# A change to a kernel

A Trainium2 kernel in raw Bass. Each change is traced through the code before it is run; then its result is given, and at the end why.

## The inputs

From the reference program:

~~~python
D_MODEL = 1024
BATCH = 1
SEQ = 256
DEPTH = 2
N_MEM = 256
HEAD_DIM = 64
MIX_WIDTH = D_MODEL
MEM_HEADS = 4
MEM_WIDTH = MEM_HEADS * HEAD_DIM
MAIN_WIDTH = MIX_WIDTH - MEM_WIDTH
SB_HEADS = MAIN_WIDTH // HEAD_DIM
CONV_WIDTH = 3
D_FF = -(-8 * D_MODEL // (3 * 256)) * 256
N_A_LAYERS = DEPTH // 2
N_B_LAYERS = DEPTH - N_A_LAYERS
BLOCK_Q = 128
EPS = 1e-6
CHUNK = 64
N_META = 16
Q_BLOCK = 128
N_MIXERS = 3
NEG_INF = -1e30
REL_BUCKETS = 32
REL_MAX_DIST = 128
REL_HEADS = 16
D_FF_2 = 2816
A_HEADS = 8
A_HD = 64
A_VD = 2 * A_HD
B_HEADS = 16
B_Q_RANK = 256
B_KV_RANK = 256
B_VD = 64
IDX_HEADS = 8
IDX_DIM = 64
TOPK_MAX = 256
C_Q_HEADS = 16
C_KV_HEADS = 2
C_GROUP = C_Q_HEADS // C_KV_HEADS
C_HD = 64
WINDOW = 128
WINDOW_CHUNKS = -(-WINDOW // CHUNK)
C_BEHIND = WINDOW_CHUNKS * CHUNK
_drawn_inputs = setup_inputs
def setup_inputs(seed=0):
    out = dict(first_inputs(seed))
    for name, value in second_inputs(seed + 1).items():
        if name != "x":
            out[name + "_2"] = value
    return out
def setup_inputs(seed=0):
    import zlib
    import numpy as np
    out = dict(_drawn_inputs(seed))
    spreads = {}
    factors = {'kv_norm': 2.742, 'mem_norm': 5.979, 'b_q_norm_2': 8.0}
    for name, (base, spread) in spreads.items():
        noise = np.random.default_rng([zlib.crc32(name.encode()), seed]).standard_normal(out[name].shape)
        drawn = base * np.exp(spread * noise) if base else spread * noise
        out[name] = __import__('jax').numpy.asarray(drawn.astype(out[name].dtype))
    for name, factor in factors.items():
        out[name] = (out[name] * factor).astype(out[name].dtype)
    return out
~~~

## The kernel

This version passes the check below. Parts that the changes do not touch are left out, as marked.

~~~python
from contextlib import ExitStack
import numpy as np
import concourse.bass as bass
from concourse import mybir
F32 = mybir.dt.float32
F32R = mybir.dt.float32r
ACT = mybir.ActivationFunctionType
ALU = mybir.AluOpType
AX = mybir.AxisListType
P = 128
D = 1024
KT = D // P
SEQ = 256
META = 16
TOK = META + SEQ
REAL = slice(META, TOK)
ALL = slice(0, TOK)
F = 2816
FT = F // P
HD = 64
MAIN = 768
MT = MAIN // P
MEM = 256
EPS = 1e-6
HEADS = 16
NEG = -1e30
TAKEN = -3e38
TOPK = 64
SLOT = 3 * KT * P
SPAN = 2 * TOK - 1
KEYS_A = META + P
QA, QB = slice(META, META + P), slice(META + P, TOK)
# ... lines 33 to 38 stand in the diff
           (-2, -2, 2), (-1, -1, 1), (0, 0, 0), (1, 1, 17), (2, 2, 18), (3, 3, 19), (4, 4, 20), (5, 5, 21),
           (6, 6, 22), (7, 7, 23), (8, 11, 24), (12, 15, 25), (16, 22, 26), (23, 31, 27), (32, 45, 28),
           (46, 63, 29), (64, 90, 30), (91, 271, 31)]
G_MIX, G_KV, G_MEM, G_FFN, G_FINAL, G_FFN1, G_LNMIX, G_FFN2 = 0, 16, 24, 32, 48, 56, 72, 88
G_FIRST = G_FFN
G_CONV, G_LATENT, G_BQ = 104, 122, 126
G_REBASE = P
class Stage:
    def __init__(self, name, count, dmas, size):
        self.name, self.count, self.dmas, self.size, self.first = name, count, dmas, size, None
class Chunks:
    def __init__(self, stages):
        self.stages, self.at, self.landed = stages, [], []
        total = [0, 0]
        for st in stages:
            st.first = len(self.at)
            for i in range(st.count):
                g = len(self.at)
                total[g % 2] += 16 * st.dmas if g > 1 else 0
                self.at.append((st, i))
                self.landed.append(total[g % 2])
def plan():
    triple = KT * P * 3
    names = [("mem0", 2, 3, triple), ("conv", MT, 3, triple), ("wo0", 4, 2, 2 * KT * P),
             ("up0", FT, 1, 2 * KT * P), ("down0", KT, 1, F),
             ("mem1", 2, 3, triple), ("stick", MT, 3, triple), ("wo1", 4, 2, 2 * KT * P),
             ("up1", FT, 1, 2 * KT * P), ("down1", KT, 1, F),
             ("up2", FT, 1, 2 * KT * P), ("down2", KT, 1, F),
             ("diff", 8, 3, triple), ("wo2", 4, 2, 2 * KT * P),
             ("up3", FT, 1, 2 * KT * P), ("down3", KT, 1, F),
# ... lines 69 to 73 left out
def two_blocks(nc, A, out):
    st, chunks = plan()
    ctx = ExitStack()
    def sb(name, shape, dt=F32, where=ctx):
        return where.enter_context(nc.sbuf_tensor(name, shape, dt))
    def sem(name):
        return ctx.enter_context(nc.semaphore(name))
    with ctx:
# ... lines 82 to 99 left out
        with ExitStack() as one:
            mg_hi, mg_lo = sb("mg_hi", [P, KT, MEM], F32R, one), sb("mg_lo", [P, KT, MEM], F32R, one)
            kv_hi, kv_lo = sb("kv_hi", [P, KT, SEQ], F32R, one), sb("kv_lo", [P, KT, SEQ], F32R, one)
            rstd_m = sb("rstd_m", [P, MEM], F32, one)
            with ExitStack() as ph:
                act1_both = sb("act1_both", [P, 2, FT, SEQ], F32R, ph)
                pair1 = sb("pair1", [P, 2, 2, SEQ], F32, ph)
                gate1, up1 = pair1[:, 0, :, :], pair1[:, 1, :, :]
            with ExitStack() as ph:
                xin, memin = sb("xin", [P, 2, D], F32, ph), sb("memin", [P, 2, D], F32, ph)
                metain = sb("metain", [META, D], F32, ph)
                vecs, vecs2 = sb("vecs", [P, P], F32, ph), sb("vecs2", [4, P], F32, ph)
            with ExitStack() as ph:
                qkv = sb("qkv", [P, 2, 3, SEQ], F32, ph)
                cu, cy = sb("cu", [P, 2, SEQ + 2], F32, ph), sb("cy", [P, 2, SEQ], F32, ph)
                vn, pm, ptm = sb("vn", [P, 2, P], F32, ph), sb("pm", [P, 4, MEM], F32, ph), sb("ptm", [P, 2, 2 * SEQ], F32, ph)
                nm1, sm1, rs1 = (sb(n, [P, 4], F32, ph) for n in ("nm1", "sm1", "rs1"))
                zm, sl = (sb(n, [P, 2, 384], F32, ph) for n in ("zm", "sl"))
                spl_hi, spl_lo = (sb(n, [P, 2, 384], F32R, ph) for n in ("spl_hi", "spl_lo"))
                tri_r, ones_r = (sb(n, [P, P], F32R, ph) for n in ("tri_r", "ones_r"))
                causal = sb("causal", [P, 384], F32, ph)
                row_sq = sb("row_sq", [P, 2, D], F32, ph)
                row_sums, row_sum = sb("row_sums", [P, 2, 2], F32, ph), sb("row_sum", [P, 2], F32, ph)
                diag = sb("diag", [P, 2, 2, P], F32, ph)
                rbT, brow = sb("rbT", [HEADS, 32], F32, ph), sb("brow", [HEADS, SPAN], F32, ph)
        bias = sb("bias", [P, HEADS, LOG])
        with ExitStack() as ph:
            act2_both = sb("act2_both", [P, 2, FT, TOK], F32R, ph)
            pair2 = sb("pair2", [P, 2, 2, TOK], F32, ph)
# ... lines 129 to 138 stand in the diff
        with ExitStack() as ph:
            kk = sb("kk", [P, 2, TOK], F32, ph)
            kk_hi, kk_lo = sb("kk_hi", [P, 2, TOK], F32R, ph), sb("kk_lo", [P, 2, TOK], F32R, ph)
            cq_hi, cq_lo = sb("cq_hi", [P, 2, SEQ], F32R, ph), sb("cq_lo", [P, 2, SEQ], F32R, ph)
            kid, wi, top = sb("kid", [P, TOK], F32, ph), sb("wi", [P, 2, 8], F32, ph), sb("top", [P, 2, 8], F32, ph)
            rel, score, vb = sb("rel", [P, 2, LOGB], F32, ph), sb("score", [P, LOGB], F32, ph), sb("vb", [P, 3, D], F32, ph)
            lq, rq = sb("lq", [P, 4], F32, ph), sb("rq", [P, 2, 4], F32, ph)
            bpt0, pair_rows = sb("bpt0", [P, SEQ], F32, ph), sb("pair_rows", [2 * META, 2], F32, ph)
            with ExitStack() as sub:
                ck, cks = (sb(n, [P, 2, TOK], F32, sub) for n in ("ck", "cks"))
                qi = sb("qi", [P, 4, SEQ], F32, sub)
                cq, cqs = (sb(n, [P, 2, SEQ], F32, sub) for n in ("cq", "cqs"))
                kd, kds, rck = (sb(n, [P, TOK], F32, sub) for n in ("kd", "kds", "rck"))
                rcq, rkd = sq[:, 0, :], sq[:, 1, :]
                wiT = sb("wiT", [8, SEQ], F32, sub)
                ckn = sb("ckn", [P, 2, TOK], F32, sub)
                ckn_hi, ckn_lo = (sb(n, [P, 2, META + TOK], F32R, sub) for n in ("ckn_hi", "ckn_lo"))
            with ExitStack() as sub:
                qs = sb("qs", [P, 2, 4, SEQ], F32, sub)
                bl = sb("bl", [P, 3, LOGB, 2], F32, sub)
                bnm, bsm, brs = (sb(n, [P, 2, 2, 2], F32, sub) for n in ("bnm", "bsm", "brs"))
                bpt = sb("bpt", [P, 2, 384], F32, sub)
        ot = bias[:, 0:5, :].rearrange("p h c -> p (h c)")[:, 0:2 * D].rearrange("p (t n) -> p t n", n=D)
        gated_sq, gated_ssq = gate1, up1[:, 0, :]
        meta_sq, meta_ssq = up1[:, 1, 0:KT * META], up1[:, 1, KT * META:KT * META + META]
        final_rstd, input_ssq = sq[:, 0, :], sq[:, 1, :]
        bank = ctx.enter_context(nc.psum_tensor("bank", [P, 8, 512], F32))
        scratch = nc.dram_tensor("bias_rows", [HEADS, SPAN], F32, kind="Internal").ap()
        skewed = nc.dram_tensor("bias_copies", [P, HEADS, SPAN], F32, kind="Internal").ap()
# ... lines 168 to 200 left out
        a_sq, a_sums, a_rms, a_qk, a_vt, a_v = (sem(n) for n in ("a_sq", "a_sums", "a_rms", "a_qk", "a_vt", "a_v"))
        a_logits, a_max, a_exp, a_pd, a_turned, a_pt = (sem(n) for n in ("a_logits", "a_max", "a_exp", "a_pd", "a_turned", "a_pt"))
        a_o, a_osq, a_osum, a_orms, a_oy = (sem(n) for n in ("a_o", "a_osq", "a_osum", "a_orms", "a_oy"))
# ... lines 204 to 212 left out
        padded, a_sq_hi, a_sq_lo = sem("padded"), sem("a_sq_hi"), sem("a_sq_lo")
# ... lines 214 to 309 left out
        def _(sp):
# ... lines 311 to 339 left out
            def pack_squares(c):
                sp.wait_ge(b_sq, rows_squared(c))
                for e, rows in enumerate((slice(0, HD), slice(HD, P))):
                    for piece, source in ((1, rows), (3, slice(HD - rows.start, P - rows.start))):
                        sp.dma_start(qs[rows, c % 2, piece, :], qs[source, c % 2, 2 * e, :]).then_inc(b_rows, 16)
# ... lines 345 to 392 left out
            def load_bias(i):
                for col, q0, rows in ((COL_A, META, P), (COL_B, META + P, P), (COL_M, 0, META)):
                    windows = bass.AP(skewed.tensor, TOK - 1 - q0, [[HEADS * SPAN - 1, rows], [SPAN, HEADS], [1, width(col)]])
                    sp.dma_start(bias[0:rows, bass.ds(2 * i, 2), col], windows[:, bass.ds(2 * i, 2), :]).then_inc(bias_in, 16)
# ... lines 397 to 440 left out
        def _(gp):
            steps = [0]
            def settle(ins):
                steps[0] += 1
                ins.then_inc(g_step, 1)
                gp.wait_ge(g_step, steps[0])
            def split(g, a, b):
                slot, t = g % 2, slice(a, b)
                gp.wait_ge(head_ready, g + 1)
                return gp.tensor_tensor(w_lo[slot][:, t], raw[slot][:, t], w_hi[slot][:, t].bitcast(F32), ALU.subtract)
# ... lines 451 to 500 left out
            def split_uv():
                gp.wait_ge(uv_hi_ready, 1)
                gp.tensor_tensor(uv_lo[:, :, :, :], uv[:, :, :, :], uv_hi[:, :, :, :].bitcast(F32), ALU.subtract).then_inc(uv_ready, 1)
# ... lines 504 to 520 left out
            gp.tensor_tensor(w_lo[1][:, n:2 * n], raw[1][:, n:2 * n], w_hi[1][:, n:2 * n].bitcast(F32),
                             ALU.subtract).then_inc(second_rest[1], 1)
# ... lines 523 to 531 left out
            def feed_forward(f):
                with gp.Fori(0, FT // 2) as i:
                    for s in range(2):
# ... lines 535 to 540 left out
                        gp.tensor_tensor(tile(f.lo, c, f.act_cols), up, tile(f.hi, c, f.act_cols).bitcast(F32),
                                         ALU.subtract).then_inc(act_ready, 1)
# ... lines 543 to 549 left out
            def split_chunks(layer):
                for c in SHARED[layer]:
                    g = st[f"mem{layer}"].first + c
                    gp.wait_ge(rest_ready, g)
                    if layer and c >= 4:
                        t = slice(0, KT * P)
                        gp.wait_ge(stick_head, c - 3)
                        gp.tensor_tensor(w_lo[g % 2][:, t], raw[g % 2][:, t], w_hi[g % 2][:, t].bitcast(F32), ALU.subtract)
                        split(g, KT * P, place(g)[0].size).then_inc(rest_ready, 1)
                    else:
                        split(g, 0, place(g)[0].size).then_inc(rest_ready, 1)
            split_chunks(0)
            sums(2)
            gp.wait_ge(rows_stored, 16)
            feed_forward(ffns[0])
            gp.wait_ge(weights_used, st["mem1"].first)
            gp.tensor_copy(tri_r[:, :], tri[:, :])
            gp.tensor_copy(ones_r[:, :], ones[:, :]).then_inc(stick_consts, 1)
            settle(gp.memset(causal[:, :], 0.0))
            gp.affine_select(out=causal[:, 0:SEQ], in_=causal[:, 0:SEQ], compare_op=ALU.is_gt, fill=NEG, base=0,
                             pattern=[[1, SEQ]], channel_multiplier=-1)
            gp.affine_select(out=causal[:, SEQ:384], in_=causal[:, SEQ:384], compare_op=ALU.is_gt, fill=NEG, base=0,
                             pattern=[[1, P]], channel_multiplier=-1).then_inc(stick_consts, 1)
            split_chunks(1)
            gp.wait_ge(y_ready, 2 * KT)
            gp.memset(bias[:, :, COL_M], 0.0).then_inc(bias_cleared, 1)
            sums(4)
            feed_forward(ffns[1])
            g, n = st["up2"].first + 2, KT * P
            gp.wait_ge(rest_ready, g)
            split(g, n, 3 * n // 2)
            gp.wait_ge(gate_rest, ffns[2].acts + 3)
            split(g, 3 * n // 2, 2 * n).then_inc(rest_ready, 1)
# ... lines 583 to 590 stand in the diff
                split(g, n, 2 * n)
                gp.wait_ge(tile_rest, first_tiles(st["diff"], c))
                split(g, 2 * n, 3 * n).then_inc(rest_ready, 1)
            g = st["wo2"].first + 1
            gp.wait_ge(tile_head, 5)
            gp.tensor_tensor(w_lo[g % 2][:, 0:n], raw[g % 2][:, 0:n], w_hi[g % 2][:, 0:n].bitcast(F32), ALU.subtract).then_inc(wo2_tile, 1)
            sums(8)
            feed_forward(ffns[3])
            for r in range(2):
                gp.dma_start(uv[:, r, :, :], A["b_w_uv_2"][0][:, r * P:(r + 1) * P, :].rearrange("h p n -> p h n")).then_inc(uv_in, 16)
            feed_forward(ffns[4])
            gp.wait_ge(weights_used, st["win"].first + 1)
            gp.memset(bpt0[:, :], 0.0)
            gp.memset(vb[:, 0, :], 0.0).then_inc(padded, 1)
            def add_squares(c):
                gp.wait_ge(drained, st["uq"].first + c + 1)
                gp.tensor_tensor(qs[:, c % 2, 0:4:2, :], qs[:, c % 2, 0:4:2, :], qs[:, c % 2, 1:4:2, :], ALU.add).then_inc(b_sq, 1)
            def add_rows(c):
                gp.wait_ge(b_rows, 64 * (c - PACK_FROM + 1))
                gp.tensor_tensor(qs[:, c % 2, 1, :], qs[:, c % 2, 1, :], qs[:, c % 2, 3, :], ALU.add).then_inc(b_sq, 1)
            for c in range(2):
                add_squares(c)
                if c == 0:
                    gp.wait_ge(rest_ready, st["uq"].first + 2)
                    split(st["uq"].first + 2, 0, st["uq"].size).then_inc(rest_ready, 1)
            gp.wait_ge(i_low_keys, 1)
            gp.wait_ge(i_kk, 2)
            gp.tensor_tensor(kk_lo[:, :, :], kk[:, :, :], kk_hi[:, :, :].bitcast(F32), ALU.subtract).then_inc(i_low_keys, 1)
            gp.wait_ge(i_mask, 1)
# ... lines 620 to 636 left out
        def _(act):
            steps = [0]
            def settle(ins):
                steps[0] += 1
                ins.then_inc(a_step, 1)
                act.wait_ge(a_step, steps[0])
# ... lines 643 to 794 left out
            def diff_mixer():
# ... lines 796 to 802 left out
                    act.wait_ge(a_oy, b + 1)
                    act.activation(y_hi[:, b, :], oy[:, :], ACT.Copy).then_inc(y_hi_ready, 1)
                def output_tile_head(q, signal):
                    g, t = first + 9, slice(q * KT * P, (q + 1) * KT * P)
                    act.wait_ge(landed[g % 2], chunks.landed[g])
                    act.wait_ge(weights_used, g - 1)
                    act.activation(w_hi[g % 2][:, t], raw[g % 2][:, t], ACT.Copy).then_inc(signal, 1)
                def squares(i):
                    act.wait_ge(parts_read, 2 * mixer_order(st["diff"], i) + 2)
                    if i:
                        act.wait_ge(a_sq_lo, i)
                        act.wait_ge(a_sums, i)
                    act.activation(asq[:, :, :], aqkv[:, i % 2, 0:2, :], ACT.Square).then_inc(a_sq, 1)
                tiles = tuple(enumerate((COL_A, COL_B, COL_M)))
                def exponentials(some):
                    for t, c in some:
                        for m in range(2):
                            ins = act.activation(al[:, m, c], al[:, m, c], ACT.Exp, bias=anm[:, t, m:m + 1], accum_out=asm[:, t, m:m + 1])
                    return ins
                for i in range(10):
                    h, b = i - 1, i - 2
                    if 0 <= h < 8:
                        act.wait_ge(a_sums, h + 1)
                        settle(act.activation(qk_norms, qk_norms, ACT.Ln, bias=eps[:, 0:1], scale=1.0 / HD))
                        act.activation(qk_norms, qk_norms, ACT.Exp, scale=-0.5).then_inc(a_rms, 1)
                    if i == 8:
                        output_tile_head(0, tile_head)
                    elif b > 0:
                        head_of_output(b - 1)
                    if 1 <= i < 7:
# ... lines 833 to 840 stand in the diff
                    if 1 <= i < 7:
                        tiles_head(i + 1, slice(KT * P, 3 * KT * P), head_ready)
                    if i == 7:
                        squares(7)
                    if h == 7:
                        act.wait_ge(a_max, 8)
                        exponentials(tiles[0:1])
                    if b >= 0:
                        act.wait_ge(a_o, b + 1)
                        act.activation(osq[:, :], bank[:, 5, 0:TOK], ACT.Square).then_inc(a_osq, 1)
                    if h == 7:
                        act.wait_ge(a_max, 9)
                        exponentials(tiles[1:]).then_inc(a_exp, 1)
                    if 0 <= h < 8:
# ... lines 855 to 862 stand in the diff
                        act.activation(asq_hi[:, :, :], asq[:, :, :], ACT.Copy).then_inc(a_sq_hi, 1)
                    if 0 <= h < 7:
                        act.wait_ge(a_max, h + 1)
                        exponentials(tiles).then_inc(a_exp, 1)
                    if b >= 0:
                        act.wait_ge(a_osum, b + 1)
                        settle(act.activation(oln[:, :], bank[:, 3, 0:TOK], ACT.Ln, bias=eps[:, 0:1], scale=1.0 / P))
                        act.activation(oln[:, :], oln[:, :], ACT.Exp, scale=-0.5).then_inc(a_orms, 1)
                    if i == 6:
                        split_ahead(first + 6)
                    if i == 8:
                        tile_ahead(st["wo2"])
                head_of_output(7)
            def values(n):
                act.wait_ge(i_vb, n + 1)
                if n == 0:
                    act.wait_ge(padded, 2)
                    act.wait_ge(rows_paired, 1)
                k, half = width(KEY_TILES[n // 2]), n % 2
                if n < 2:
                    for e in range(2):
                        heads = bank[0:2 * META, VALUE_BANKS[n], :].rearrange("p (h e n) -> p h e n", e=2, n=HD)[:, :, e, :]
                        to = vb[0:2 * META, 0, half * 512:(half + 1) * 512].rearrange("p (h e n) -> p h e n", e=2, n=HD)[:, :, e, :]
                        ins = act.activation(to, heads, ACT.Copy, scale=pair_rows[:, e:e + 1])
                    ins.then_inc(i_vb_out, 1)
                    return
                act.activation(vb[0:k, n // 2, half * 512:(half + 1) * 512], bank[0:k, VALUE_BANKS[n], :], ACT.Copy).then_inc(i_vb_out, 1)
            def index():
                win, uqi = st["win"].first, st["uqi"].first
# ... lines 892 to 1125 left out
        def _(v):
            steps = [0]
            def settle(ins):
                steps[0] += 1
                ins.then_inc(v_step, 1)
                v.wait_ge(v_step, steps[0])
            def split(stage, pair, s):
# ... lines 1133 to 1138 left out
                v.tensor_tensor(w_lo[slot][:, 0:n], raw[slot][:, 0:n], w_hi[slot][:, 0:n].bitcast(F32), ALU.subtract).then_inc(rest_ready, 1)
            def split_gate(ups, pair, s):
                slot = (ups.first + s) % 2
                v.wait_ge(gate_head, ups.acts + 2 * pair + s + 1)
                v.tensor_tensor(w_lo[slot][:, GATE], raw[slot][:, GATE], w_hi[slot][:, GATE].bitcast(F32), ALU.subtract).then_inc(gate_rest, 1)
            def split_up(ups, pair, s):
                slot = (ups.first + s) % 2
                v.wait_ge(head_ready, ups.first + 2 * pair + s + 1)
                v.tensor_tensor(w_lo[slot][:, UP], raw[slot][:, UP], w_hi[slot][:, UP].bitcast(F32), ALU.subtract).then_inc(rest_ready, 1)
# ... lines 1148 to 1150 left out
            def prepare(e, d, s, src):
                if prep_targets[e]:
                    v.wait_ge(xg_hi_ready, xg_first[e] + (d // 2 * 2 + 2 if e < 2 else d + 1))
                for t, (hi, lo, gain, cols) in enumerate(prep_targets[e]):
                    ins = v.scalar_tensor_tensor(out=tile(lo, d, cols), in0=src, scalar=column(gains, gain + d),
                                                 in1=tile(hi, d, cols).bitcast(F32), op0=ALU.mult, op1=ALU.subtract)
                    if t == len(prep_targets[e]) - 1:
                        ins.then_inc(xg_ready, 1)
            def tile_ahead(n):
                slot = (outs[n][0].first + 2) % 2
                v.wait_ge(tile_head, (3, 4, 6, 7)[n])
                v.tensor_tensor(w_lo[slot][:, AHEAD], raw[slot][:, 0:KT * P], w_hi[slot][:, AHEAD].bitcast(F32),
                                ALU.subtract).then_inc(tile_rest, 1)
            def first_tile_of(g):
                t = slice(0, KT * P)
                v.wait_ge(diff_head, g - st["diff"].first - 1)
                v.tensor_tensor(w_lo[g % 2][:, t], raw[g % 2][:, t], w_hi[g % 2][:, t].bitcast(F32), ALU.subtract).then_inc(tile_rest, 1)
# ... lines 1168 to 1171 left out
            def split_first_tile(g):
                v.wait_ge(tile_head, g + 1)
                v.tensor_tensor(w_lo[g][:, first_tile], raw[g][:, first_tile], w_hi[g][:, first_tile].bitcast(F32),
                                ALU.subtract).then_inc(tile_rest, 1)
# ... lines 1176 to 1189 left out
            v.tensor_tensor(w_lo[0][:, second_tile_of], raw[0][:, second_tile_of], w_hi[0][:, second_tile_of].bitcast(F32),
                            ALU.subtract).then_inc(second_rest[0], 1)
# ... lines 1192 to 1214 left out
            def lambda_ends():
                v.wait_ge(lam_exp, 1)
                settle(v.tensor_tensor(lam[:, :], edots[:, 0:1], edots[:, 1:2], ALU.subtract))
# ... lines 1218 to 1240 left out
            def stick_chain(u, take):
# ... lines 1242 to 1251 left out
                v.tensor_tensor(spl_lo[:, :, :], soft_tail, spl_hi[:, :, :].bitcast(F32), ALU.subtract).then_inc(s_soft_lo, 1)
                take(1)
                v.wait_ge(s_tails, u + 1)
                v.tensor_tensor(zm[:, :, :], zm[:, :, :], bank[:, 6:8, 0:384], ALU.subtract).then_inc(s_loga, 1)
                take(2)
            def pair_end(y_n, d):
                v.wait_ge(y_hi_ready, y_n + 1)
                v.tensor_tensor(y_lo[:, d, REAL], bank[:, 3, 0:SEQ], y_hi[:, d, REAL].bitcast(F32), ALU.subtract).then_inc(y_ready, 1)
# ... lines 1260 to 1268 left out
            def first_mixers(layer, e):
# ... lines 1270 to 1274 left out
                def take_part(u, p):
                    if u < 2:
                        factor, scale = (rstd_m[:, :], None) if p < 2 else (rstd[:, REAL], HD ** -0.5)
                        take(m, u, p, qkv[:, u % 2, (1, 2, 0)[p], :], bank[:, p, 0:SEQ], factor, scale)
                    elif u < 2 + MT:
                        take(main, u - 2, p, qkv[:, u % 2, p, :], bank[:, p, 0:SEQ], rstd[:, REAL])
                take_part(0, 0)
                take_part(0, 1)
# ... lines 1283 to 1286 left out
                take_part(0, 2)
                if not layer:
                    copy_others()
                for c in range(2 + MT):
                    def next_part(p):
                        take_part(c + 1, p)
# ... lines 1293 to 1299 left out
                        if not layer:
                            (other_inputs if c == 0 else lambda_ends)()
                        pair_end(y0 + c, 6 + c)
                    elif layer:
                        stick_chain(c - 2, next_part)
                        if c == MT + 1:
                            tile_ahead(1)
                        pair_end(y0 + c, c - 2)
                    else:
                        v.wait_ge(drained, m.first + c + 1)
                        convolve(c - 2)
                        next_part(0)
                        split_next()
                        next_part(1)
                        v.wait_ge(y_hi_ready, y0 + c + 1)
                        v.tensor_tensor(y_lo[:, c - 2, REAL], cy[:, c % 2, :], y_hi[:, c - 2, REAL].bitcast(F32), ALU.subtract).then_inc(y_ready, 1)
                        next_part(2)
                if not layer:
                    tile_ahead(0)
            def diff_mixer():
                stage = st["diff"]
                tiles = tuple(enumerate((COL_A, COL_B, COL_M)))
                v.wait_ge(rstd_ready, 8)
                v.wait_ge(bias_ready, 1)
                def scale_queries_and_keys(h):
                    v.wait_ge(a_rms, h + 1)
                    for m in range(2):
                        ins = v.scalar_tensor_tensor(out=aqkv[:, h % 2, m, :], in0=aqkv[:, h % 2, m, :], scalar=small[:, 1 + m:2 + m],
                                                     in1=qk_norms[:, m, :], op0=ALU.mult, op1=ALU.mult)
                    ins.then_inc(a_qk, 1)
# ... lines 1330 to 1335 stand in the diff
                        if i < 8:
# ... lines 1337 to 1347 stand in the diff
                        elif h == 6:
                            v.wait_ge(rest_ready, stage.first + h + 2)
                            split_ahead(stage.first + h)
                        v.wait_ge(a_logits, h + 1)
                        for some in (tiles[0:1], tiles[1:]) if h == 7 else (tiles,):
                            cols = slice(some[0][1].start, some[-1][1].stop)
                            settle(v.tensor_tensor(al[:, :, cols], bank[:, 6:8, cols], bias[:, h:HEADS:8, cols], ALU.add))
                            for t, c in some:
                                ins = v.tensor_reduce(anm[:, t, :], al[:, :, c], AX.X, ALU.max, negate=True)
                            ins.then_inc(a_max, 1)
                        if h == 7:
                            rest_of_output(b - 1)
# ... lines 1360 to 1373 stand in the diff
                        for t, c in tiles:
                            ins = v.tensor_scalar(apd[:, c], al[:, 1, c], ars[:, t, 1:2], None, ALU.mult)
                        settle(ins)
                        for t, c in tiles:
                            ins = v.scalar_tensor_tensor(out=apd[:, c], in0=al[:, 0, c], scalar=ars[:, t, 0:1], in1=apd[:, c],
                                                         op0=ALU.mult, op1=ALU.add)
                        ins.then_inc(a_pd, 1)
                    if i == 7:
                        scale_queries_and_keys(7)
                    take_part(2)
                    if i == 9:
                        tile_ahead(2)
                    if b >= 0:
                        v.wait_ge(a_orms, b + 1)
                        v.wait_ge(y_ready, 2 * KT + b)
                        v.scalar_tensor_tensor(out=oy[:, :], in0=bank[:, 5, 0:TOK], scalar=small[:, 0:1], in1=oln[:, :],
                                               op0=ALU.mult, op1=ALU.mult).then_inc(a_oy, 1)
                rest_of_output(7)
            def index():
                win, uqi, uq = st["win"].first, st["uqi"].first, st["uq"].first
                v.wait_ge(rstd_ready, 11)
                v.wait_ge(i_cq_raw, 1)
                v.tensor_tensor(cq[:, :, :], bank[:, 3:5, 0:SEQ], across(rstd[:, REAL], 2), ALU.mult).then_inc(drained, 1)
                v.wait_ge(weights_used, win + 1)
                v.scalar_tensor_tensor(out=wiT[:, :], in0=bank[0:8, 5, REAL], scalar=8 ** -0.5, in1=rstd[0:8, REAL],
                                       op0=ALU.mult, op1=ALU.mult).then_inc(i_w, 1)
                for rows in (0, 32):
                    v.tensor_tensor(kd[rows:rows + 32, :], bank[HD + rows:HD + rows + 32, 5, 0:TOK], rstd[0:32, :], ALU.mult)
                v.tensor_tensor(kd[HD:P, :], bank[HD:P, 5, 0:TOK], rstd[HD:P, :], ALU.mult).then_inc(i_kid, 1)
# ... lines 1403 to 1409 left out
                v.tensor_tensor(cq_lo[:, :, :], cq[:, :, :], cq_hi[:, :, :].bitcast(F32), ALU.subtract).then_inc(i_cq_ready, 1)
# ... lines 1411 to 1426 left out
                for e in range(2):
                    t = slice(e, 2 * META, 2)
                    v.tensor_tensor(ckn_lo[:, :, t], ckn[:, :, 0:META], ckn_hi[:, :, t].bitcast(F32), ALU.subtract)
                t = slice(2 * META, META + TOK)
                v.tensor_tensor(ckn_lo[:, :, t], ckn[:, :, REAL], ckn_hi[:, :, t].bitcast(F32), ALU.subtract).then_inc(i_low_keys, 1)
# ... lines 1432 to 1453 left out
            def pick_mixer():
# ... lines 1455 to 1458 left out
                def low_queries(c):
                    hi, lo = late_queries(c)
                    v.wait_ge(drained, first + c + 1)
                    v.tensor_tensor(lo, banks[:, :, P:SEQ], hi.bitcast(F32), ALU.subtract).then_inc(b_q_lo, 1)
# ... lines 1463 to 1483 left out
                for i in range(1, 12):
# ... lines 1485 to 1488 left out
                    if i >= 4:
                        v.wait_ge(y_hi_ready, 3 * KT + i - 3)
                        v.tensor_tensor(y_lo[:, i - 4, REAL], bank[:, 2, HD:HD + SEQ], y_hi[:, i - 4, REAL].bitcast(F32),
                                        ALU.subtract).then_inc(y_ready, 1)
# ... lines 1493 to 1505 left out
            def second_tile(n):
# ... lines 1507 to 1509 left out
                v.tensor_tensor(w_lo[g % 2][:, t], raw[g % 2][:, t], w_hi[g % 2][:, t].bitcast(F32), ALU.subtract).then_inc(rest_ready, 1)
# ... lines 1511 to 1538 left out
            def feed_forward(f, before_last=None):
# ... lines 1540 to 1558 left out
                def split_halves():
                    slot, half = downs.first % 2, F // 2
                    for q, (there, count, signal) in enumerate(((half_head, f.n + 1, half_rest), (head_ready, downs.first + 1, rest_ready))):
                        t = slice(q * half, (q + 1) * half)
                        v.wait_ge(there, count)
                        v.tensor_tensor(w_lo[slot][:, t], raw[slot][:, t], w_hi[slot][:, t].bitcast(F32), ALU.subtract).then_inc(signal, 1)
# ... lines 1565 to 1606 left out
                if e == 5:
                    v.wait_ge(meta_hi, 1)
                    for d in range(KT):
                        v.scalar_tensor_tensor(out=xg_lo[:, d, 0:META], in0=x[:, d, 0:META], scalar=column(gains, G_FFN1 + d),
                                               in1=xg_hi[:, d, 0:META].bitcast(F32), op0=ALU.mult, op1=ALU.subtract)
# ... lines 1612 to 1654 left out
        def _(pe):
# ... lines 1656 to 1692 left out
            def turn(to, src, rows=P):
                return pe.transpose(out=to, in_=src, identity=ident[0:rows, 0:rows])
            pe.wait_ge(ident_ready, 1)
            def fill(n):
                for _ in range(n):
                    turn(bank[:, 6, 0:P], ident[:, :])
            fill(13)
            def turn_inputs(n, src):
                for t in range(2):
                    ins = turn(input_tile(n)[:, t * P:(t + 1) * P], src[:, t, n % KT * P:(n % KT + 1) * P])
                if n % 2:
                    ins.then_inc(turned, 1)
            for half in range(2):
# ... lines 1706 to 1708 left out
                if half == 0:
                    fill(2)
                    pe.wait_ge(vec_first, 48)
                    turn(bank[:, 7, 0:G_FIRST], vecs[0:G_FIRST, :], G_FIRST).then_inc(vecs_turned, 1)
# ... lines 1713 to 1727 left out
            def other_inputs():
                pe.wait_ge(vec_in, 16 * 14)
                pe.wait_ge(x_copied, 2)
                turn(bank[:, 6, 0:P], vecs[:, :])
                turn(bank[:, 6, P:P + 3], vecs2[0:3, :], 3).then_inc(vecs_turned, 1)
                pe.wait_ge(meta_in, 16)
                for d in range(KT):
                    ins = turn(bank[:, 5, d * META:(d + 1) * META], metain[:, d * P:(d + 1) * P], META)
# ... lines 1736 to 1738 left out
            def turn_values(g, q):
                pe.wait_ge(drained, g + 1)
                for t in range(2):
                    ins = turn(bank[:, 6, t * P:(t + 1) * P], qkv[:, q, 2, t * P:(t + 1) * P])
                ins.then_inc(v_turned, 1)
            def mem_steps(u, g, q, mixer, y_n):
# ... lines 1745 to 1751 left out
                def turn_probs():
                    pe.wait_ge(m_probs, u + 1)
                    pe.wait_ge(v_ready, attends("mem", u) + 1)
                    for e in range(2):
                        for t in range(2):
                            for k in range(2):
                                ins = turn(bank[:, 6 + e, k * SEQ + t * P:k * SEQ + (t + 1) * P],
# ... lines 1759 to 1890 left out
                            early(layer, p, range(EARLY if p == 2 else EARLY + 1))
                        if u == 0 and layer and p == 0:
                            stats(e)
                        if u == 0 and not layer:
                            (x_turned, lambda: row_stats(1), other_inputs)[p]()
                        if steps[p + 1] and (u, p) != (1, 1):
                            steps[p + 1]()
                    if u < 2:
                        steps = mem_steps(2 * layer + u, g, u % 2, mixer_order(m, u), n)
                    else:
                        steps = stick_steps(u - 2, g, u % 2, mixer_order(main, u - 2), n) if layer and u < 2 + MT else [None] * 4
            def diff_steps(h):
                q = h % 2
                def sums():
                    if h:
                        pe.wait_ge(a_max, h)
                    else:
                        pe.wait_ge(padded, 1)
                    if h == 7:
                        pe.wait_ge(a_sq, 8)
                        for m in range(2):
                            ins = mm(bank[:, 6 + m, 0:TOK], lhsT=halves[:, :], rhs=asq[:, m, :], start=True, stop=True)
                        ins.then_inc(a_sums, 1)
                        return
                    pe.wait_ge(a_sq_lo, h + 1)
                    for m in range(2):
                        mm(bank[:, 6 + m, 0:TOK], lhsT=halves_r[:, :], rhs=asq_hi[:, m, :], start=True, stop=False)
                        ins = mm(bank[:, 6 + m, 0:TOK], lhsT=halves_r[:, :], rhs=asq_lo[:, m, :], start=False, stop=True)
                    ins.then_inc(a_sums, 1)
# ... lines 1920 to 1926 stand in the diff
                def logits():
                    pe.wait_ge(a_qk, h + 1)
                    for col, queries in ((COL_A, QA), (COL_B, QB), (COL_M, slice(0, P))):
                        for m in range(2):
                            ins = mm(bank[:, 6 + m, col], lhsT=aqkv[half(m), q, 0, queries], rhs=aqkv[half(m), q, 1, 0:width(col)],
                                     start=True, stop=True)
# ... lines 1933 to 1954 stand in the diff
                return sums, turn_values, logits, turn_probs, outputs, out_sums
            def diff_mixer():
                stage, steps = st["diff"], [diff_steps(h) for h in range(8)]
                for i in range(8):
                    def part(p, tiles=range(KT)):
                        mixer_part(stage, i, p, xg, ALL, operand(7) if i == 0 and p == 0 else None, tiles)
                        if i == 0 and p == 0:
                            stats(7)
                    sums, turn_values, logits, _, _, _ = steps[i - 1] if i else [None] * 6
                    _, _, _, turn_probs, outputs, out_sums = steps[i - 2] if i > 1 else [None] * 6
                    for step in (lambda: part(0), sums, lambda: part(1), turn_probs,
                                 lambda: part(2, range(4)), logits, turn_values, outputs, lambda: part(2, range(4, KT)), out_sums):
                        if step:
                            step()
                sums, turn_values, logits, turn_probs, outputs, out_sums = steps[7]
                early(2, 0, range(5))
                sums()
                early(2, 1, range(5))
                steps[6][3]()
                logits()
                turn_values()
                steps[6][4]()
                early(2, 2, range(5))
                steps[6][5]()
                for p in range(3):
                    early(2, p, range(5, EARLY))
                early(2, 3, range(4))
                turn_probs()
                early(2, 3, range(4, EARLY))
# ... lines 1984 to 1990 left out
            def index():
# ... lines 1992 to 2008 left out
                for t in range(2):
                    ins = turn(bank[:, 7, t * 8:(t + 1) * 8], wiT[:, t * P:(t + 1) * P], 8)
# ... lines 2011 to 2074 left out
            def pick_steps(c):
# ... lines 2076 to 2115 left out
                def turn_probs():
# ... lines 2117 to 2121 left out
                    for e in range(2):
                        for i, a in enumerate((META, KEYS_A + META, KEYS_A + META + P)):
                            turn(bank[:, 5 + e, i * P:(i + 1) * P], bl[:, c % 3, a:a + P, e])
                    for i, a in enumerate((0, KEYS_A)):
                        ins = turn(bank[0:2 * META, 7, i * P:(i + 1) * P], bl[:, c % 3, a:a + META, :].rearrange("p m e -> p (m e)"))
# ... lines 2127 to 2358 left out
            def output(n):
                for i, d in enumerate(range(KT - LAST, KT) if n else range(KT - LAST)):
                    pe.wait_ge(drained, ffns[5].downs.first + d + 1)
                    for t in range(2):
                        ins = turn(turned_output(n, t)[:, i * P:(i + 1) * P], x[:, d, META + t * P:META + (t + 1) * P])
# ... lines 2364 to 2379 left out
~~~

## The check

Each version is built for the chip and then run in the instruction-level simulator with its race detector on. The run must end, and the outputs must be finite and agree with the reference within bounds. A version can fail by a data race, a semaphore race, a deadlock, NaN or inf, wrong values, a read of memory that it has not written, or a refusal by the build. The simulator fills memory that was never written with NaN and refuses most reads of bytes that still belong to an earlier tile.

## Change 1, to the kernel above

~~~diff
--- before.py
+++ after.py
@@ -33,6 +33,7 @@
 COL_A, COL_B, COL_M = slice(0, KEYS_A), slice(KEYS_A, KEYS_A + TOK), slice(KEYS_A + TOK, KEYS_A + TOK + META)
 LOG = KEYS_A + TOK + META
 LOGB = KEYS_A + TOK
+STACK = [slice(32 * r, 32 * r + META) for r in range(3)]
 KEY_TILES = (slice(0, META), QA, QB)
 BUCKETS = [(-271, -91, 15), (-90, -64, 14), (-63, -46, 13), (-45, -32, 12), (-31, -23, 11), (-22, -16, 10),
            (-15, -12, 9), (-11, -8, 8), (-7, -7, 7), (-6, -6, 6), (-5, -5, 5), (-4, -4, 4), (-3, -3, 3),
@@ -129,10 +130,10 @@
             gate2, up2 = pair2[:, 0, :, :], pair2[:, 1, :, :]
         with ExitStack() as ph:
             aqkv = sb("aqkv", [P, 2, 3, TOK], F32, ph)
-            asq, avn = sb("asq", [P, 2, TOK], F32, ph), sb("avn", [P, 3, P], F32, ph)
+            asq, avn = sb("asq", [P, 2, TOK], F32, ph), sb("avn", [P, 2, P], F32, ph)
             al, apd = sb("al", [P, 2, LOG], F32, ph), sb("apd", [P, LOG], F32, ph)
             anm, asm, ars = (sb(n, [P, 3, 2], F32, ph) for n in ("anm", "asm", "ars"))
-            apt, apt0 = sb("apt", [P, 384], F32, ph), sb("apt0", [P, TOK], F32, ph)
+            apt, apt0, avn0 = sb("apt", [P, 384], F32, ph), sb("apt0", [P, TOK], F32R, ph), sb("avn0", [P, P], F32R, ph)
             osq, oln, oy = (sb(n, [P, TOK], F32, ph) for n in ("osq", "oln", "oy"))
             asq_hi, asq_lo = (sb(n, [P, 2, TOK], F32R, ph) for n in ("asq_hi", "asq_lo"))
             halves_r = sb("halves_r", [P, P], F32R, ph)
@@ -583,8 +584,9 @@
             feed_forward(ffns[2])
             gp.wait_ge(weights_used, st["diff"].first)
             gp.tensor_copy(halves_r[:, :], halves[:, :])
-            gp.memset(apt0[:, :], 0.0)
-            gp.memset(avn[:, 0, :], 0.0).then_inc(padded, 1)
+            settle(gp.memset(apt[:, 0:TOK], 0.0))
+            gp.tensor_copy(apt0[:, :], apt[:, 0:TOK])
+            gp.tensor_copy(avn0[:, :], apt[:, 0:P]).then_inc(padded, 1)
             for c in range(2, 8):
                 g, n = st["diff"].first + c, KT * P
                 gp.wait_ge(rest_ready, g)
@@ -833,8 +835,9 @@
                         tiles_head(i + 1, slice(0, KT * P), diff_head)
                     if b >= 0:
                         act.wait_ge(a_turned, b + 1)
-                        act.activation(apt[:, :], bank[:, 3, 0:384], ACT.Copy)
-                        act.activation(apt0[0:META, :], bank[0:META, 4, 0:TOK], ACT.Copy).then_inc(a_pt, 1)
+                        act.activation(apt0[STACK[0], :], bank[0:META, 4, 0:TOK], ACT.Copy).then_inc(a_pt, 1)
+                        act.activation(apt0[STACK[2], :], bank[0:META, 4, 0:TOK], ACT.Copy)
+                        act.activation(apt[:, :], bank[:, 3, 0:384], ACT.Copy).then_inc(a_pt, 1)
                     if i == 8:
                         head_of_output(b - 1)
                         output_tile_head(1, head_ready)
@@ -855,8 +858,9 @@
                         act.wait_ge(a_vt, h + 1)
                         if not h:
                             act.wait_ge(padded, 1)
-                        act.activation(avn[0:META, 0, :], bank[0:META, 4, 0:P], ACT.Copy)
-                        act.activation(avn[:, 1:3, :], bank[:, 4, P:3 * P].rearrange("p (a b) -> p a b", b=P), ACT.Copy).then_inc(a_v, 1)
+                        for rows in STACK[0:2]:
+                            act.activation(avn0[rows, :], bank[0:META, 4, 0:P], ACT.Copy)
+                        act.activation(avn[:, :, :], bank[:, 4, P:3 * P].rearrange("p (a b) -> p a b", b=P), ACT.Copy).then_inc(a_v, 1)
                     if i < 7:
                         squares(i)
                         act.wait_ge(a_sq, i + 1)
@@ -1330,6 +1334,12 @@
                 def rest_of_output(b):
                     v.wait_ge(y_hi_ready, 2 * KT + b + 1)
                     v.tensor_tensor(y_lo[:, b, :], oy[:, :], y_hi[:, b, :].bitcast(F32), ALU.subtract).then_inc(y_ready, 1)
+                def low_probs(b):
+                    v.wait_ge(a_pt, 3 * b + 1)
+                    v.tensor_tensor(apt0[STACK[1], :], bank[0:META, 4, 0:TOK], apt0[STACK[0], :].bitcast(F32), ALU.subtract).then_inc(a_pt, 1)
+                def low_values(h):
+                    v.wait_ge(a_v, 2 * h + 1)
+                    v.tensor_tensor(avn0[STACK[2], :], bank[0:META, 4, 0:P], avn0[STACK[0], :].bitcast(F32), ALU.subtract).then_inc(a_v, 1)
                 for i in range(10):
                     h, b = i - 1, i - 2
                     def take_part(p):
@@ -1337,11 +1347,10 @@
                             take(stage, i, p, aqkv[:, i % 2, p, :], bank[:, p, 0:TOK], rstd[:, :])
                     if 0 <= h < 7:
                         scale_queries_and_keys(h)
-                    if b > 0 and i != 8:
-                        rest_of_output(b - 1)
                     take_part(0)
-                    if i == 7:
-                        take_part(1)
+                    take_part(1)
+                    if b >= 0:
+                        low_probs(b)
                     if 0 <= h < 8:
                         if h < 6:
                             first_tile_of(stage.first + h + 2)
@@ -1360,14 +1369,15 @@
                             g, t = st["wo2"].first + 1, slice(KT * P, 2 * KT * P)
                             v.wait_ge(head_ready, g + 1)
                             v.tensor_tensor(w_lo[g % 2][:, t], raw[g % 2][:, t], w_hi[g % 2][:, t].bitcast(F32), ALU.subtract).then_inc(rest_ready, 1)
-                    if i != 7:
-                        take_part(1)
+                    if b > 0 and i != 8:
+                        rest_of_output(b - 1)
                     if i < 7:
                         if i:
                             v.wait_ge(a_sums, i)
                         v.wait_ge(a_sq_hi, i + 1)
                         v.tensor_tensor(asq_lo[:, :, :], asq[:, :, :], asq_hi[:, :, :].bitcast(F32), ALU.subtract).then_inc(a_sq_lo, 1)
                     if 0 <= h < 8:
+                        low_values(h)
                         v.wait_ge(a_exp, h + 1)
                         settle(v.reciprocal(ars[:, :, :], asm[:, :, :]))
                         settle(v.tensor_scalar(ars[:, :, 1], ars[:, :, 1], lam[:, 0:1], None, ALU.mult))
@@ -1920,7 +1930,7 @@
                 def turn_values():
                     pe.wait_ge(drained, st["diff"].first + h + 1)
                     if h:
-                        pe.wait_ge(a_pt, h)
+                        pe.wait_ge(a_pt, 3 * h)
                     for t, keys in enumerate(KEY_TILES):
                         ins = turn(bank[0:width(keys), 4, t * P:(t + 1) * P], aqkv[:, q, 2, keys])
                     ins.then_inc(a_vt, 1)
@@ -1933,22 +1943,22 @@
                     ins.then_inc(a_logits, 1)
                 def turn_probs():
                     pe.wait_ge(a_pd, h + 1)
-                    pe.wait_ge(a_v, h + 1)
+                    pe.wait_ge(a_v, 2 * (h + 1))
                     if h:
                         pe.wait_ge(a_orms, h)
                     for i, c in enumerate((META, KEYS_A + META, KEYS_A + META + P)):
                         turn(bank[:, 3, i * P:(i + 1) * P], apd[:, c:c + P])
-                    turn(bank[0:META, 4, 0:META], apd[0:META, COL_M], META)
+                    turn(bank[0:META, 4, 0:P], apd[:, COL_M])
                     for i, c in enumerate((0, KEYS_A)):
                         ins = turn(bank[0:META, 4, META + i * P:META + (i + 1) * P], apd[:, c:c + META])
                     ins.then_inc(a_turned, 1)
                 def outputs():
-                    pe.wait_ge(a_pt, h + 1)
+                    pe.wait_ge(a_pt, 3 * (h + 1))
                     if h:
                         pe.wait_ge(a_oy, h)
-                    mm(bank[:, 5, 0:TOK], lhsT=avn[:, 0, :], rhs=apt0[:, :], start=True, stop=False)
-                    mm(bank[:, 5, META:TOK], lhsT=avn[:, 1, :], rhs=apt[:, 0:SEQ], start=False, stop=False)
-                    mm(bank[:, 5, META + P:TOK], lhsT=avn[:, 2, :], rhs=apt[:, SEQ:384], start=False, stop=True).then_inc(a_o, 1)
+                    mm(bank[:, 5, 0:TOK], lhsT=avn0[:, :], rhs=apt0[:, :], start=True, stop=False)
+                    mm(bank[:, 5, META:TOK], lhsT=avn[:, 0, :], rhs=apt[:, 0:SEQ], start=False, stop=False)
+                    mm(bank[:, 5, META + P:TOK], lhsT=avn[:, 1, :], rhs=apt[:, SEQ:384], start=False, stop=True).then_inc(a_o, 1)
                 def out_sums():
                     pe.wait_ge(a_osq, h + 1)
                     mm(bank[:, 3, 0:TOK], lhsT=ones[:, :], rhs=osq[:, :], start=True, stop=True).then_inc(a_osum, 1)
~~~

### Trace

1. Hunks in order.
- Constants: `STACK` = rows 0:16, 32:48, 64:80.
- Buffers: `avn` 3 to 2 tiles; `apt0` becomes F32R; new `avn0` [128,128] F32R.
- GpSimd: zeroes `apt[:, 0:TOK]`, then copies it to `apt0` and `avn0`; `padded`.
- ScalarE: copies of bank 4 rows 0:16 to `apt0` stacks 0 and 2, and `apt` from bank 3; `a_pt` +2.
- ScalarE: `avn0` stacks 0 and 1, then `avn`; `a_v` +1.
- VectorE: new `low_probs` and `low_values`, each +1.
- VectorE: `take_part(1)` moves forward, `rest_of_output(b - 1)` moves back, and the two new calls go in.
- TensorE: waits become 3h, 2(h+1), 3(h+1); the COL_M transpose widens to [16,128]; the first output matmul reads `avn0` and `apt0`.

2. Space. `avn` loses 512 B per partition and `avn0` adds 512 B, so the sum is unchanged. `apt` is now written early by GpSimd. It starts after aqkv 6528, asq 2176, avn 1024, al 3456, apd 1728 and about 72 B, near byte 15.0K of the phase. It lies within the bytes of `act2_both` (47872 B), as does old `apt0`. `gp.wait_ge(weights_used, st["diff"].first)` covers the end of that buffer's matmul reads for both.

3. Initial zeros. `settle(gp.memset(apt...))` waits before the two copies read it, so the cores are ordered. The increment on the last copy comes when all eight cores end it, and each core did its share of the first copy before. ScalarE waits `padded` 1 at h=0 (i=1), before its first write of `apt` at i=2. Every row of `avn0` and `apt0` is thus written before it is read.

4. Arithmetic. Rows 0:16 give p_hi·v_hi. Rows 32:48 give p_lo (stack 1 of `apt0`)·v_hi (stack 1 of `avn0`). Rows 64:80 give p_hi·v_lo. The other rows are 0·0. The missing term is p_lo·v_lo, which is tiny. The real-key tiles move from `avn` 1,2 to 0,1 in both writer and reader. Values agree.

5. Operand rules. `low_probs` has one PSUM input and one SBUF input, with output at partition 32; `low_values` outputs at 64. There is only one PSUM tensor input, and not two SBUF inputs, so the Trainium skill's VectorE quadrant hang has no instruction of its kind here. Starts are 0, 32 and 64. Both operands of the first matmul are F32R. The passing `kd[rows:rows + 32]` line also shifts partitions on this engine.

6. Wide transpose. Is `apd[:, COL_M]` finite on rows 16:128? Logits for COL_M use queries `slice(0, P)`, bias COL_M is memset to 0.0 on all rows, and the exponentials and `apd` run on all rows. So yes. The output covers columns 0:128; the next transposes overwrite 16:144 and 144:272 on the same in-order engine. Columns 0:16 keep the meta result, and 16:272 hold the wanted ones.

7. `a_pt`, b=0: ScalarE waits `a_turned` 1, first copy gives 1. `low_probs` waits 1. The last ScalarE copy and VectorE bring it to 3 in either order. Can b=1's first increment arrive before 3? It needs `a_turned` 2, from a `turn_probs(1)` that follows `outputs(0)`, which waited 3. For b=7, `low_probs` waits 22; 21 was awaited by `outputs(6)`. The 3b+1 threshold can be met first only by ScalarE's own first copy. `a_v`, h=0: ScalarE to 1, VectorE to 2; the next ScalarE increment follows `turn_values(1)`, which waits `a_pt` 3, behind `turn_probs(0)` with `a_v` 2. For h=7: 15, then 16. Both counts are clean.

8. Overwrites. ScalarE writes `apt0` for b after `a_turned` b+1, and TensorE had finished `outputs(b-1)` by then. It writes `avn0` for h after `a_vt` h+1, but `outputs(h-1)` is issued after `turn_values(h)`; does it still read? In the same ScalarE iteration `act.wait_ge(a_o, b + 1)` with b=h-1 precedes the copies, so that closes. Bank 4: `turn_values(h)` waits `a_pt` 3h, all three readers; `turn_probs(h)` waits `a_v` 2(h+1), covering `low_values`.

9. Bank 4 again. After `a_pt` reaches 3b+1, ScalarE reads bank 4 for stack 2 while `low_probs` may read the same bank and quadrant. The Trainium skill's PSUM page says two engines colliding on one bank × quadrant raise an error, reads against reads included. Nothing orders these two reads. No byte is written by either in the overlap: outputs are rows 64:80 and 32:48. By the page this is a chip hazard; whether the simulator's detector counts two reads is not shown. It remains open as the main risk.

10. VectorE order, middle trip i=4. `take_part(1)` needs part 1 of stage 4, behind `sums(3)`, which wants `a_max` 3 and `a_sq_lo` 4, both from trip 3. Overwriting `aqkv[:, 0, 1]` is safe, since trip 3 waited `a_logits` 3. `low_probs(2)` needs `turn_probs(2)`: `a_pd` 3, `a_v` 6, `a_orms` 2, all from trip 3 or earlier. `rest_of_output(1)` then needs a y_hi that ScalarE made at the start of its trip. It precedes this trip's write of `oy`, guarded by `y_ready` 2·KT+2.

11. Last trips. At i=7 `low_probs(5)` precedes `low_values(6)` and `scale_queries_and_keys(7)`; `squares(7)` wants parts 0 and 1, both drained earlier. At i=8, `rest_of_output(5)` stays in the h==7 branch. At i=9, `low_probs(7)` now stands before `rest_of_output(6)` and `tile_ahead(2)`. It needs `turn_probs(7)`, which TensorE issues after `early(2, p, range(5, EARLY))`. Would that use y tile 6? That would be a cycle if EARLY were 7 or more. EARLY is in left-out lines. The other call uses `EARLY + 1` tiles ahead of the last stick mixer's later steps, where at most seven y tiles (6, 7, 0 to 4) seem available; that points to EARLY ≤ 6, so only tile 5 is needed, from i=8. `tile_ahead(2)` serves chunk 2 of wo2, while groups 0 to 3 fill chunks 0 and 1. No cycle in the printed lines.

12. Weighing. Counts, aliasing, arithmetic and zeros hold. The riskiest new access is `low_probs` reading bank 4 beside ScalarE's stack 2 copy; for data it is closed by `a_pt` 3b+1 and the full 3(b+1) before any overwrite, leaving only a read-read bank meeting. A cycle through EARLY is the second, less likely. The forecast is a pass, with B as the chief alternative.

Verdict before the run: it passes the check (chance of passing: 75 in 100).

### Result

The version failed with a data race.

~~~text
PsumBankConflict: PSUM bank conflict (core 0): DVE READ(bank) and the earlier Activation READ(bank) both use PSUM bank 4, partitions 0-31, and nothing orders them: the earlier instruction is Activation instruction #612 and engine DVE is only synchronized with Activation instructions through #611.
Prior Instruction I-2767 : ACT Activation out=[dt.float32r@apt0_set+17408:[[272, 16], [1, 272]]] in=[dt.float32@bank_set+2048:[[4096, 16], [1, 272]], 0, 1, 0] func=ActivationFunctionType.Copy 
Current Instruction I-5084 : DVE TensorTensor wait:S[a_pt]>=1 out=[dt.float32r@apt0_set+8704:[[272, 16], [1, 272]]] in=[dt.float32@bank_set+2048:[[4096, 16], [1, 272]], dt.float32@apt0_set:[[272, 16], [1, 272]]] op=AluOpType.subtract  update:S[a_pt]++1
~~~

## Trying a fix

Step 9 found it. ScalarE #612 is the `apt0[STACK[2], :]` copy, while the `a_pt` increment sits on #611, the stack 0 copy. `low_probs(0)` passes `a_pt` 1 and reads bank 4, partitions 0-31, unordered. Moving that increment to the stack 2 copy orders both reads.

~~~diff
--- before.py
+++ after.py
@@ -836,6 +836,6 @@
                     if b >= 0:
                         act.wait_ge(a_turned, b + 1)
-                        act.activation(apt0[STACK[0], :], bank[0:META, 4, 0:TOK], ACT.Copy).then_inc(a_pt, 1)
-                        act.activation(apt0[STACK[2], :], bank[0:META, 4, 0:TOK], ACT.Copy)
+                        act.activation(apt0[STACK[0], :], bank[0:META, 4, 0:TOK], ACT.Copy)
+                        act.activation(apt0[STACK[2], :], bank[0:META, 4, 0:TOK], ACT.Copy).then_inc(a_pt, 1)
                         act.activation(apt[:, :], bank[:, 3, 0:384], ACT.Copy).then_inc(a_pt, 1)
                     if i == 8:
~~~

The count 3b+1 now follows both ScalarE reads of bank 4, and the later ScalarE copy reads bank 3. Totals stay 3 per head. `low_values` already waits behind every bank 4 copy of its head. No buffer grows. The remaining risk is a cycle at i=9, where `low_probs(7)` precedes `rest_of_output(6)` and the left-out `EARLY` decides; a pass is likely. Chance of passing: 85 in 100.

The patched version passed the check.

The pass confirms that counting from the stack 2 copy orders the two reads, and that `low_probs(7)` closes no cycle through the left-out `EARLY`; no run was made on a chip. The patch cures the fault and keeps the whole change. It gives up only the overlap of `low_probs` with the stack 2 copy. Waiting for `3 * b + 2` in `low_probs` would also order them, but behind the bank 3 copy too.

## Why change 1 failed

The deciding rule is that two engines may not access one PSUM bank and 32-partition quadrant unordered, two reads included. The check enforces it, and the Trainium skill's PSUM page says that such reads collide, raise an error and mostly return wrong data on a chip when they overlap. Before the change ScalarE alone read this bank between the transposes, and TensorE's waits on `a_pt` and `a_v` ordered its writes.

The trace in hindsight. Step 9 found the exact pair and noted correctly that "Nothing orders these two reads". It then left open whether the detector counts two reads, and step 12 ranked this below a pass. The list of what the check fails does not name PSUM bank conflicts, but the PSUM page's "reads against reads included", which step 9 itself cited, already made the version wrong. The order is missing on every schedule, because the first increment comes before the second copy.

Step 12's claim that the access is closed "for data" holds only for the order between writes and reads; two reads that collide can themselves return wrong data on a chip, so its "only a read-read bank meeting" was too mild. The value `3b+1` covered the first copy alone. The later waits for 3(b+1) protect the bank against overwriting and do nothing between the two readers.

Step 7's recount of the thresholds holds, and the patched version keeps them. It asked only which increments meet them, not which reads they leave uncovered. `low_values` shows the contrast: its `a_v` wait is met by an increment placed after all ScalarE reads of that head's transposed values in bank 4. The ScalarE reads of the same head's probabilities come later, so they are not behind that wait, as the try's "every bank 4 copy of its head" would have it; they wait for `a_turned`, and `turn_probs(h)` raises it only after `a_v` 2(h+1), which includes `low_values`. Step 11's guess at `EARLY` did not bear on this fault, and the patched version's pass bears out its finding of no cycle.

To carry over. When a change makes a second engine access a PSUM bank, check that every access by the first engine to that bank and 32-partition quadrant, reads included, is ordered either before or after it, and not only the one whose increment it awaits.
